# A change to a kernel

A Trainium2 kernel in raw Bass. Each change is traced through the code before it is run; then its result is given, and at the end why.

## The inputs

From the reference program:

~~~python
D_MODEL = 1024
BATCH = 1
SEQ = 256
DEPTH = 1
GRID_W = 64
CTX_LEN = 256
N_HEADS = 6
QK_NOPE_DIM = 128
QK_ROPE_DIM = 64
V_HEAD_DIM = 128
Q_LORA_RANK = 384
KV_LORA_RANK = 256
MLA_WIDTH = N_HEADS * V_HEAD_DIM
FOURIER_GROUPS = 4
FOURIER_GROUP_DIM = 64
FOURIER_WIDTH = FOURIER_GROUPS * FOURIER_GROUP_DIM
MIX_WIDTH = MLA_WIDTH + FOURIER_WIDTH
IN_PROJ_WIDTH = FOURIER_WIDTH + Q_LORA_RANK + KV_LORA_RANK + QK_ROPE_DIM
ROPE_BASE = 10000.0
Q_BLOCK = 128
N_EXPERTS = 32
TOP_K = 4
D_FF = 1024
SWIGLU_LIMIT = 7.0
SWIGLU_ALPHA = 1.702
EXPERT_BLOCK = 128
RMS_EPS = 1e-6
N_MOD = 6
D_A = D_MODEL // 2
GMLP_GROUPS = 4
GMLP_CHUNK = 128
D_B = D_MODEL // 2
CONV_WIDTH = 31
HEAD_DIM = 64
N_HEADS_2 = D_MODEL // 128
D_C = N_HEADS_2 * HEAD_DIM
MOBA_BLOCK = 256
MOBA_TOPK = 3
Q_CHUNK = 128
N_BRANCH = 3
D_BRANCH = 512
W_IN_COLS = 3 * D_A + 3 * D_B + 4 * D_C + N_BRANCH * D_MODEL
ALPHA = (2 * DEPTH) ** 0.25
BETA = (8 * DEPTH) ** -0.25
LN_EPS = 1e-5
DEPTH_3 = 2
N_MOD_3 = 9
def setup_inputs(seed=0):
    out = dict(first_inputs(seed))
    for name, value in second_inputs(seed + 1).items():
        if name != "x":
            out[name + "_2"] = value
    for name, value in third_inputs(seed + 2).items():
        if name != "x":
            out[name + "_3"] = value
    return out
def setup_inputs(seed=0):
    import zlib
    import numpy as np
    out = dict(_drawn_inputs(seed))
    spreads = {}
    factors = {'norm_ffn_post': 2.742,
     'norm_q_lat': 6.343,
     'b_gate': 8.0,
     'b_up': 8.0,
     'b_down': 8.0,
     'mod_b_3': 5.453,
     'norm_g_3': 3.539,
     'pool_scale_3': 6.277,
     'diff_lambda_3': 8.0,
     'diff_subln_g_3': 7.573}
    for name, (base, spread) in spreads.items():
        noise = np.random.default_rng([zlib.crc32(name.encode()), seed]).standard_normal(out[name].shape)
        drawn = base * np.exp(spread * noise) if base else spread * noise
        out[name] = jnp.asarray(drawn.astype(out[name].dtype))
    for name, factor in factors.items():
        out[name] = (out[name] * factor).astype(out[name].dtype)
    return out
~~~

## The kernel

This version passes the check below. Parts that the changes do not touch are left out, as marked.

~~~python
from contextlib import ExitStack, contextmanager
import concourse.bass as bass
import numpy as np
from concourse import mybir
F32 = mybir.dt.float32
F32R = mybir.dt.float32r
I32 = mybir.dt.int32
ALU = mybir.AluOpType
ACT = mybir.ActivationFunctionType
AX = mybir.AxisListType.X
P = 128
D = 1024
SEQ = 256
TT = SEQ // P
# ... lines 15 to 18 left out
H_MLA, NOPE, ROPE, VDIM = 6, 128, 64, 128
# ... lines 20 to 22 left out
E, TOPK, DFF = 32, 4, 1024
# ... lines 24 to 26 left out
ROWS = 4
# ... lines 28 to 32 left out
WINDOWS = (2, 4, 8, 16)
# ... lines 34 to 43 left out
class Signal:
    def __init__(self, nc, name, unit=1):
        self.sem, self.unit = nc.alloc_semaphore(name=name), unit
        self.sent, self.seen, self.turn, self.base = 0, {}, 0, 0
    def up(self):
        self.sent += self.unit
        return self.sem, self.unit
    def own(self, back=0):
        return self.sem, self.turn + (self.sent - back * self.unit)
    def next(self, eng, n=1):
        who = eng.engine
        self.seen[who] = self.seen.get(who, self.base) + n * self.unit
        return self.sem, self.turn + self.seen[who]
# ... lines 57 to 65 left out
        before = [(s.sent, s.seen.get(eng.engine, s.base)) for s, _ in per_turn]
# ... lines 67 to 77 left out
class Core:
    def __init__(self, ctx, nc, ins, out):
        self.nc, self.ins, self.out, self.ctx = nc, ins, out, ctx
# ... lines 81 to 83 left out
        sb = lambda name, shape: ctx.enter_context(nc.sbuf_tensor(name, shape, F32))
        self.stage_signals, self.family_signals = [], {}
        self.x = sb("x", [P, TT, D])
        self.hT = sb("hT", [P, KT, SEQ])
# ... lines 88 to 114 left out
    def column(self, name, at=0, n=1):
        a = self.vec[name] + at
        return self.cols[:, a:a + n]
    def claim(self, pe, b):
        if self.filled[b].sent:
            pe.wait_ge(self.emptied[b].sem, self.filled[b].turn + self.filled[b].sent)
    def read(self, eng, b):
        return self.emptied[b].sem, self.filled[b].turn + self.filled[b].seen[eng.engine]
    def copied(self, pe, *banks):
        for b in banks:
            pe.wait_ge(self.emptied[b].sem, self.filled[b].turn + self.filled[b].sent)
class Stage:
    def __init__(self, core, name, family=None):
        self.core, self.nc, self.name, self.ctx, self.family = core, core.nc, name, ExitStack(), family
# ... lines 129 to 135 left out
    def sb(self, name, shape, dtype=F32):
        return self.ctx.enter_context(self.nc.sbuf_tensor(f"{self.name}_{name}", shape, dtype))
    def sem(self, name, unit=1):
        if self.family is not None and name in self.core.family_signals:
            signal = self.core.family_signals[name]
            signal.base, signal.seen = signal.sent, {}
            return signal
        signal = Signal(self.nc, f"{self.name}_{name}", unit)
        if self.family is not None:
            self.core.family_signals[name] = signal
        self.core.stage_signals.append(signal)
        return signal
# ... lines 148 to 151 left out
class RowTiles:
    def __init__(self, core, st, groups, home):
        self.core, self.tiles = core, []
# ... lines 155 to 160 left out
        for tile, landed, rows, _, group, a in self.tiles:
# ... lines 162 to 169 left out
    def tensor(self, pe, b, first, end):
        at = self.tiles[first][3]
        for tile, landed, rows, column, group, _ in self.tiles[first:end]:
# ... lines 173 to 180 left out
        self.core, self.nc, self.ins = core, core.nc, core.ins
# ... lines 182 to 195 left out
        nc, core = self.nc, self.core
# ... lines 197 to 225 left out
class SideSums:
    def __init__(self, st, w, first, n_pieces, acc, n_turns, slot=None, bias=None):
        self.st, self.rows, self.acc, self.first = st, KT // 2, acc, first
        self.per_turn = n_pieces // n_turns
        self.n_pieces, self.before, self.n_turns = n_pieces, n_pieces % n_turns, n_turns
# ... lines 231 to 241 left out
        self.turn = [(x, self.per_turn) for x in self.loads + self.w_used] + [(self.step, (2 * KT - 2) * self.per_turn)]
    def gpsimd(self, pool, ready=None):
        def load(s, cols):
            self.st.nc.gpsimd.dma_start(self.slot[s][:], self.w[:, s * self.rows:(s + 1) * self.rows, cols])\
                .then_inc(*self.w_in[s].up())
# ... lines 247 to 278 left out
class Norm:
    def __init__(self, st, x, hT, scale=None, shift=None, tag="", normalise=False, xn=None,
                 squared=False):
        self.st, self.x, self.hT, self.scale, self.shift = st, x, hT, scale, shift
        self.normalise, self.squared = normalise or scale is not None, squared
# ... lines 284 to 307 left out
        nc, core = self.st.nc, self.st.core
# ... lines 309 to 342 left out
        nc, core = self.st.nc, self.st.core
# ... lines 344 to 356 left out
    def tensor(self, pe, wait=True):
        nc, core = self.st.nc, self.st.core
# ... lines 359 to 374 left out
class RmsResidual:
    def __init__(self, st, banks, row, y, junk):
        self.st, self.banks, self.row, self.y, self.junk = st, banks, row, y, junk
        self.small = st.sb("post_small", [P, 4, TT])
        self.sq = st.sb("post_sq", [P, TT, 2])
        self.squared, self.total, self.root, self.inv, self.added = [st.sem(f"post_{n}") for n in (
            "squared", "total", "root", "inv", "added")]
    def parts(self):
# ... lines 383 to 385 left out
    def scalar(self, act):
        core, run = self.st.core, self.st.nc.scalar.activation
        core.load_root(act)
        for t, n, b, o in self.parts():
            act.wait_ge(*core.filled[b].next(act))
            run(self.junk[:, t, o], core.bank[b][:], ACT.Square, accum_out=self.sq[:, t, n:n + 1])\
                .then_inc(*self.squared.up())
# ... lines 393 to 397 left out
    def vector(self, dve):
        core, vec, small = self.st.core, self.st.nc.vector, self.small
        for t, n, b, o in self.parts():
            dve.wait_ge(*core.filled[b].next(dve))
            if n == 0:
                dve.wait_ge(*self.squared.next(dve, 2))
# ... lines 404 to 418 left out
def mla(core):
    nc, ins = core.nc, core.ins
    tab = ins["tables"]
    with Stage(core, "mla") as st:
# ... lines 423 to 481 left out
        with Stage(core, "mla_norm") as s0:
# ... lines 483 to 489 left out
            def _(sp):
# ... lines 491 to 495 left out
                for which in range(2):
                    sp.dma_start(brows[which:P:32, :], ins["b_mod"][0:4, :]).then_inc(*brows_in.up())
# ... lines 498 to 563 left out
        with Stage(core, "mla_heads") as s1:
# ... lines 565 to 585 left out
            post = RmsResidual(s1, (3, 4, 5, 6), apost, hidden, ctx_x)
# ... lines 587 to 602 left out
            at = {}
# ... lines 604 to 610 left out
            def free(what):
                return core.emptied[at[what][0]].up()
            def taken(eng, *whats):
                for what in whats:
                    b, n = at[what]
# ... lines 616 to 618 left out
            def _(pe):
                bank = core.bank
                for half in range(2):
                    pe.wait_ge(*w_in_in[half].next(pe))
                    for t in range(TT):
                        for n in range(2):
# ... lines 625 to 627 left out
                            for k in range(4 * half, 4 * half + 4):
                                last = nc.tensor.matmul(bank[b][:, 0:448], core.hT[:, k, t * P:(t + 1) * P],
# ... lines 630 to 646 left out
                for k in range(KT):
                    for s, src in enumerate((core.hT, ctx_hT)):
# ... lines 649 to 723 left out
                def turn(p):
                    taken(pe, ("rope", p))
                    core.claim(pe, 2)
                    fill(nc.tensor.matmul(bank[2][:, SEQ:], table("turn1"), rot[:, 0, :], start=True, stop=True),
                         2, ("turned", p))
# ... lines 729 to 736 left out
                def scores(p):
# ... lines 738 to 741 left out
                    for t in range(TT):
                        mine = slice(t * P, (t + 1) * P)
# ... lines 744 to 747 left out
                        for i in range(2):
                            b, rows = 3 + 2 * i + t, slice(i * ROPE, (i + 1) * ROPE)
# ... lines 750 to 796 left out
                turn(0)
# ... lines 798 to 807 left out
                turn(1)
# ... lines 809 to 814 left out
                turn(2)
# ... lines 816 to 822 left out
                early, late = (0, 1, 2, 3, 6, 7), (4, 5)
                out(0, early)
                values(2)
                out(1, early)
# ... lines 827 to 829 left out
                out(2, early + late)
                out(3, early + late)
# ... lines 832 to 834 left out
            def _(sp):
# ... lines 836 to 853 left out
                sp.dma_start(apost, ins["norm_attn_post"].partition_broadcast(P)).then_inc(*gain_in.up())
# ... lines 855 to 859 left out
                for m in range(2):
                    core.experts_w.load(sp, 0, m)
            @block.vector
            def _(dve):
# ... lines 864 to 892 left out
                for b in (5, 7):
                    src = ready(dve, ("ctx", b))
                    for h in range(2):
                        j = 2 * (b - 4) + h
                        op = vec.tensor_scalar(ctx_hT[:, j, :], src[:, h * SEQ:(h + 1) * SEQ], core.mod1[:, 3, j:j + 1],
                                               core.mod1[:, 2, j:j + 1], ALU.mult, ALU.add)
# ... lines 899 to 986 left out
                vec.tensor_copy(core.mod1[:, 4, :], src[:, 0:KT])
                vec.scalar_tensor_tensor(core.mod1[:, 5, :], src[:, KT:2 * KT], 1.0, pre["norm_ffn_pre"],
# ... lines 989 to 996 left out
                post.vector(dve)
            @block.scalar
            def _(act):
# ... lines 1000 to 1018 left out
                for t in range(TT):
                    src = ready(act, ("px", t, 1))
                    run(px[:, t, 448:], src[:, 0:448], ACT.Copy).then_inc(*free(("px", t, 1)))
                    if t == 0:
                        for b in (4, 6):
                            src = ready(act, ("ctx", b))
                            for h in range(2):
                                j = 2 * (b - 4) + h
                                op = run(ctx_hT[:, j, :], src[:, h * SEQ:(h + 1) * SEQ], ACT.Identity,
                                         scale=core.mod1[:, 3, j:j + 1], bias=core.mod1[:, 2, j:j + 1])
# ... lines 1029 to 1054 left out
                def exponents(p):
                    for i, t in BLOCKS:
                        n = (2 * p + i) * TT + t
                        act.wait_ge(*top.next(act))
                        run(prob[i][:, t, :], core.bank[at["scores", p, i, t][0]][:], ACT.Exp, bias=soft[:, 1, n:n + 1],
# ... lines 1060 to 1084 left out
                take_turned(2)
                for b in (3, 4, 5, 6):
                    core.filled[b].catch_up(act, 1)
                post.scalar(act)
class FirstItem:
    def __init__(self, st):
        self.h_rows = st.sb("h_rows", [P, TT, D])
# ... lines 1092 to 1099 stand in the diff
    return slice(first, first + (P - 1) * ROWS + 1, ROWS)
def route(core, item, gatesT, info, first_slot, expert_of, weights_of, n_items, ends_of, weights):
    nc, ins = core.nc, core.ins
    N = ITEMS + 1
    with Stage(core, "route") as st:
        wr, br = st.sb("wr", [P, KT, E]), st.sb("br", [P, E])
# ... lines 1106 to 1112 stand in the diff
        top8 = st.sb("top8", [P, TT, 8])
        some, need, neg_top, total, inv = [st.sb(n, [P, TT]) for n in ("some", "need", "neg_top", "total", "inv")]
        rounds, ends, past = [st.sb(n, [P, E]) for n in ("rounds", "ends", "past")]
        over_by = st.sb("over_by", [P, E, 4])
        column = st.sb("column", [P, 3])
        diagonal = st.sb("diagonal", [P, 2, N])
        owner = st.sb("owner", [P, N])
        step, topped, exped, gated, masked, chosen, listed = [st.sem(n) for n in (
            "step", "topped", "exped", "gated", "masked", "chosen", "listed")]
        logits_copied, x_copied, xs_done = st.sem("logits_copied"), st.sem("x_copied"), st.sem("xs_done")
        by_expert = lambda a: a.rearrange("p t e -> p e t")
        block = st.block()
        @block.sync
        def _(sp):
            table = lambda name, n: ins["tables"][:, AT[name]:AT[name] + n]
            sp.dma_start(wr[:], ins["w_router"].rearrange("(k p) n -> p k n", p=P)).then_inc(*w_in.up())
            sp.dma_start(br[:], ins["b_router"].partition_broadcast(P)).then_inc(*b_in.up())
# ... lines 1130 to 1140 stand in the diff
            norm.tensor(pe, wait=False)
            pe.wait_ge(*w_in.next(pe))
            core.claim(pe, 4)
            for k in range(KT):
                if k % 2 == 0:
                    core.copied(pe, k // 2)
                last = nc.tensor.matmul(bank[4][0:E, 0:SEQ], wr[:, k, :], core.hT[:, k, :],
# ... lines 1148 to 1150 left out
            pe.wait_ge(*logits_copied.next(pe))
# ... lines 1152 to 1155 left out
            for t in range(TT):
                for n in range(2):
                    b = 2 * t + n
                    core.claim(pe, b)
                    for j in range(4):
                        last = nc.tensor.transpose(bank[b][:, j * P:(j + 1) * P],
                                                   core.hT[:, 4 * n + j, t * P:(t + 1) * P], core.ident[:])
# ... lines 1163 to 1179 left out
            for t in range(TT):
                for n in range(2):
                    last = nc.tensor.matmul(bank[7][n * SLOTS:(n + 1) * SLOTS, :], item.choice[:, t, :],
                                            item.h_rows[:, t, n * 512:(n + 1) * 512], start=t == 0, stop=t == TT - 1)
# ... lines 1184 to 1190 left out
            for j in range(4):
                last = nc.tensor.transpose(bank[7][:, j * P:(j + 1) * P], item.x_rows[:, adjacent(j)], core.ident[:])
# ... lines 1193 to 1196 left out
        def _(act):
            run = nc.scalar.activation
            norm.scalar(act)
            def take(n):
                for b in (2 * n, 2 * n + 1):
                    act.wait_ge(*core.filled[b].next(act))
                    run(item.h_rows[:, n, b % 2 * 512:(b % 2 + 1) * 512], core.bank[b][:], ACT.Copy)\
# ... lines 1204 to 1214 left out
            run(item.x_rows[:], core.bank[7][:], ACT.Copy).then_inc(*core.emptied[7].up())
            act.wait_ge(*core.emptied[7].own())
            act.sem_inc(x_copied.up()[0], 1)
            act.wait_ge(*core.filled[7].next(act))
            run(item.xs[:], core.bank[7][:], ACT.Copy).then_inc(*core.emptied[7].up())
        @block.vector
        def _(dve):
# ... lines 1222 to 1227 left out
            norm.vector(dve)
# ... lines 1229 to 1232 left out
            dve.sem_inc(logits_copied.up()[0], 1)
# ... lines 1234 to 1269 left out
            for t in range(TT):
                op = vec.tensor_scalar(item.choice[:, t, :], item.slot_no[:, 0:SLOTS], info[:, 0, t:t + 1], None,
# ... lines 1272 to 1293 left out
            vec.tensor_scalar(owner[:], core.bank[4][:, 0:N], E - 1.0, None, ALU.min).then_inc(*core.emptied[4].up())
            dve.wait_ge(*core.read(dve, 4))
            vec.tensor_copy(weights_of[:], owner[:]).then_inc(*step.up())
class ExpertWeights:
    def __init__(self, st):
        self.nc, self.ins, self.parts = st.nc, st.core.ins, KT // ROWS
        self.all = st.sb("raw", [P, 3 * self.parts * ROWS * D])
# ... lines 1301 to 1308 stand in the diff
        self.nc.sync.dma_start(to, source.rearrange("o (p k) n -> p (o k) n", p=P)).then_inc(landed, 16)
    def load(self, sp, which, m, free=None):
        for q in range(self.parts):
            p = self.parts * m + q
# ... lines 1313 to 1323 stand in the diff
    PIECES = 3 * PARTS
    raw, landed = weights.raw, weights.landed
# ... lines 1326 to 1332 stand in the diff
        residual_of_y = RmsResidual(st, range(4), post, y, h_rows)
        post_ready = st.sem("post_ready")
        cur = st.sb("cur", [P, 2 * KT + 3 * TT + 2])
        LEAST = E
        items = nc.values_load(n_items[0:1, 0:1], min_val=LEAST, max_val=ITEMS)
        sem = lambda n: st.sem(n).sem
        used = [sem(f"used{i}") for i in range(PIECES)]
        g_copied, u_copied, y_copied = [sem(f"{n}_copied") for n in "guy"]
        g_turned, u_turned = sem("g_turned"), sem("u_turned")
# ... lines 1342 to 1349 left out
        G, U, Y, X = 4, 5, 6, 7
        turned = lambda b: core.bank[b][:].rearrange("p (j h s) -> p j h s", h=2, s=SLOTS)
        tiles = lambda a: a[:].rearrange("p (j h s) -> p j h s", h=2, s=SLOTS)
        def after(eng, semaphore, count):
            if not (isinstance(count, int) and count <= 0):
                eng.wait_ge(semaphore, count)
        def number(eng):
            return eng.value_load(n_items[0:1, 0:1], min_val=LEAST, max_val=ITEMS)
        def expert_at(eng, e):
            at = weights_of[0:1, e:e + 1] if isinstance(e, int) else weights_of[0:1, bass.ds(e, 1)]
            return eng.value_load(at, min_val=0, max_val=E - 1)
        def ended(eng, e):
            at = ends_of[0:1, e:e + 1] if isinstance(e, int) else ends_of[0:1, bass.ds(e, 1)]
# ... lines 1363 to 1404 stand in the diff
                        kt = ROWS * q + k
                        for h in range(2):
                            last = nc.tensor.matmul(bank[b][h * HALF:(h + 1) * HALF, :], stationary(kt),
                                                    raw[p][:, k, h * C:(h + 1) * C], start=kt == 0, stop=kt == KT - 1)
                    last.then_inc(used[p], 1)
            def gate(e, expert, q):
                product(expert, 0, G, lambda kt: tiles(xs)[:, kt % 4, kt // 4, :], [q])
            def up(e, expert):
                after(pe, u_taken, e)
                product(expert, 1, U, lambda kt: tiles(xs)[:, kt % 4, kt // 4, :])
            def down(expert, q):
                product(expert, 2, Y, lambda kt: tiles(act_s)[:, kt % 4, kt // 4, :], [q])
            def turn(count, rows, copied, b, done):
                after(pe, copied, count)
                for j in range(4):
                    last = nc.tensor.transpose(bank[b][:, j * P:(j + 1) * P], rows[:, adjacent(j)], core.ident[:])
                last.then_inc(done, 1)
            def gather(e):
                after(pe, choice_ready, e)
                after(pe, xs_ready, e - 1)
                for t in range(TT):
                    for n in range(2):
                        last = nc.tensor.matmul(bank[X][n * HALF:(n + 1) * HALF, :], choice[:, t, :],
                                                h_rows[:, t, n * C:(n + 1) * C], start=t == 0, stop=t == TT - 1)
# ... lines 1429 to 1435 left out
            def scatter(e, end=False):
                after(pe, spread_ready, e + 1)
                after(pe, y_copied, e + 1)
                for t in range(TT):
                    for h in range(2):
                        rows = slice(h * HALF, (h + 1) * HALF)
                        op = nc.tensor.matmul(bank[2 * t + h][:], spread[rows, t * P:(t + 1) * P], ys[rows, :],
                                              start=False, stop=end)
                        if end:
                            op.then_inc(*core.filled[2 * t + h].up())
            after(pe, xs_ready, 0)
            first = expert_at(pe, 0)
            for q in range(PARTS):
                gate(0, first, q)
            gather(1)
            up(0, first)
            turn(1, g_rows, g_copied, G, g_turned)
            turn(1, x_rows, x_copied, X, x_turned)
            turn(1, u_rows, u_copied, U, u_turned)
            pe.wait_ge(*item.bias_in.next(pe))
            for t in range(TT):
                for h in range(2):
                    core.claim(pe, 2 * t + h)
                    nc.tensor.matmul(bank[2 * t + h][:], gatesT[:, t * P:(t + 1) * P], bd[:, h * C:(h + 1) * C],
                                     start=True, stop=False)
            with pe.Fori(1, items) as e:
                after(pe, xs_ready, e)
                after(pe, g_taken, e)
                expert = expert_at(pe, e)
                for q in range(PARTS):
                    gate(e, expert, q)
# ... lines 1467 to 1471 left out
                turn(e + 1, g_rows, g_copied, G, g_turned)
                spreading(e - 1, Y, y_copied, e)
                up(e, expert)
                turn(e + 1, x_rows, x_copied, X, x_turned)
                turn(e + 1, u_rows, u_copied, U, u_turned)
# ... lines 1477 to 1481 left out
            for q in range(PARTS):
# ... lines 1483 to 1486 left out
        def _(act):
# ... lines 1488 to 1494 left out
            def take_y(e):
                after(act, used[PIECES - 1], e + 1)
                run(ys[:], bank[Y][:], ACT.Copy).then_inc(y_copied, 1)
            def take_g(e):
                after(act, used[PARTS - 1], e + 1)
                run(g_rows[:], bank[G][:], ACT.Copy).then_inc(g_copied, 1)
            def take_u(e):
                take_rows(e + 1)
                after(act, used[2 * PARTS - 1], e + 1)
                run(u_rows[:], bank[U][:], ACT.Copy).then_inc(u_copied, 1)
# ... lines 1505 to 1509 left out
            with act.Fori(1, items) as e:
# ... lines 1511 to 1517 left out
        def _(dve):
            bank, vec = core.bank, nc.vector
            def choose(e, at):
                after(dve, gathered, e - 1)
                for t in range(TT):
                    op = vec.tensor_scalar(choice[:, t, :], slot_no[:, 0:SLOTS], at[:, t:t + 1], None, ALU.is_equal)
# ... lines 1524 to 1527 left out
            bias = lambda name, mine: core.cols[:, bass.ds(mine * KT + core.vec[name], KT)]
            def owner(e, more=0):
                at = slice(e + more, e + more + 1) if isinstance(e, int) else bass.ds(e + more, 1)
                return dve.value_load(expert_of[0:1, at], min_val=0, max_val=E - 1 + more)
# ... lines 1532 to 1535 left out
            def expert(e, first):
# ... lines 1537 to 1542 left out
                vec.tensor_copy(cur[:, RANK:NEXT], row(info[:, bass.ds(mine, 1), :])).then_inc(own, 1)
                vec.tensor_copy(cur[:, NEXT:START], row(info[:, bass.ds(following, 1), 0:TT])).then_inc(own, 1)
                vec.tensor_copy(cur[:, START:], first_slot[:, e:e + 2] if first else first_slot[:, bass.ds(e, 2)])\
# ... lines 1546 to 1558 left out
                after(dve, g_turned, e + 1)
                vec.tensor_tensor(tiles(gate), turned(G), wide(cur[:, 0:KT]), ALU.add).then_inc(g_taken, 1)
# ... lines 1561 to 1572 left out
            expert(0, True)
            with dve.Fori(1, items) as e:
                expert(e, False)
            dve.wait_ge(*item.post_in.next(dve))
            vec.tensor_tensor(post[:], post[:], core.gate1[:, 1, :], ALU.mult).then_inc(*post_ready.up())
# ... lines 1578 to 1580 left out
def experts(core):
    nc, ins = core.nc, core.ins
    with Stage(core, "experts") as st:
        gatesT = st.sb("gatesT", [E, SEQ])
        y = core.hT[:].rearrange("p k n -> p (k n)").rearrange("p (t n) -> p t n", t=TT)
        info = st.sb("info", [P, E + 1, 2 * TT])
        first_slot = st.sb("first_slot", [P, ITEMS + 1])
        expert_of, weights_of = [st.sb(n, [P, ITEMS + 1], I32) for n in ("expert_of", "weights_of")]
        n_items = st.sb("n_items", [P, 1], I32)
        ends_of = st.sb("ends_of", [P, E], I32)
# ... lines 1591 to 1596 stand in the diff
def second(core):
    nc, ins = core.nc, core.ins
    tab = ins["tables"]
    with Stage(core, "second") as st:
        pT = core.big
        A_U, A_V, A_G, B_VAL, B_GLU, B_G, C_Q, C_K, C_V, C_G, MERGE = range(0, 44, 4)
        tiles = lambda a, n=4: pT[:, a:a + n, :]
# ... lines 1604 to 1607 left out
        ring = core.ring
        w_k = [ring[:, s, :].rearrange("p (k n) -> p k n", k=KT) for s in range(2)]
        w_out = [ring[:, s, :].rearrange("p (k n) -> p k n", k=4) for s in range(2)]
# ... lines 1611 to 1629 left out
        mixedT = core.hT
        slot_in = core.slot_in
        consts_in, branch_in, out_in, ln_in = [st.landed(n) for n in ("consts_in", "branch_in", "out_in", "ln_in")]
        norm = Norm(st, core.x, core.hT)
        S = {n: st.sem(n) for n in ("padded", "sig_glu", "conv", "silu_a", "silu_b", "silu_c", "var", "dev",
                                       "av_ready", "step", "z_ready", "neg_top", "exped", "prob_ready",
                                       "centred", "squared", "chan_var", "chan_dev", "scaled", "cv_ready", "yb_ready",
# ... lines 1637 to 1642 left out
        def _(sp):
            sp.dma_start(brow, ins["mod_b_3_row"][2 * D:3 * D].partition_broadcast(P)).then_inc(*brow_in.up())
            sp.dma_start(sg[:], ins["sg_w_2"].rearrange("g t s -> t g s")).then_inc(*consts_in.up())
            for i, name in enumerate(("v_ln_g_2", "v_ln_b_2", "sg_b_2")):
                sp.dma_start(rows[:, i, :], ins[name].partition_broadcast(P)).then_inc(*consts_in.up())
# ... lines 1648 to 1651 left out
            with turns(sp, W2 // 1024 - 1, (slot_in[0], 1), (slot_in[1], 1), (core.filled[1], 1),
                       (core.filled[3], 1)) as i:
                for s in range(2):
                    sp.wait_ge(*core.filled[1 + 2 * s].next(sp))
                    sp.dma_start(w_k[s], w_in[:, :, bass.ds(i * 1024 + (1024 + s * 512), 512)])\
# ... lines 1657 to 1667 left out
            for i, name in enumerate(("ln_g_2", "ln_b_2")):
                sp.dma_start(ln_rows[:, i, :], ins[name].partition_broadcast(P)).then_inc(*ln_in.up())
# ... lines 1670 to 1672 left out
        def _(pe):
            bank = core.bank
            norm.tensor(pe)
            def project(count, between=lambda b: None):
                with turns(pe, count, (slot_in[0], 1), (slot_in[1], 1), *[(core.filled[b], 1) for b in range(4)]):
                    for s in range(2):
                        pe.wait_ge(*slot_in[s].next(pe))
                        for q in range(2):
                            b = 2 * s + q
                            core.claim(pe, b)
                            for f in (2 * q, 2 * q + 1):
                                for k in range(KT):
                                    last = nc.tensor.matmul(bank[b][:, (f % 2) * SEQ:(f % 2 + 1) * SEQ],
                                                            w_k[s][:, k, f * P:(f + 1) * P], core.hT[:, k, :],
# ... lines 1687 to 1756 left out
            pe.wait_ge(*S["squared"].next(pe))
# ... lines 1758 to 1810 left out
        def _(act):
            bank, run = core.bank, nc.scalar.activation
            norm.scalar(act)
            def take(first, count, func):
                with turns(act, count, *[(core.filled[b], 1) for b in range(4)],
                           *[(core.emptied[b], 1) for b in range(4)]) as i:
                    for b in range(4):
                        act.wait_ge(*core.filled[b].next(act))
                        run(pT[:, bass.ds(i * 8 + (first + 2 * b), 2), :],
# ... lines 1820 to 1839 left out
            run(glu[:, :, 0:SEQ], tiles(B_GLU), ACT.Square).then_inc(*S["squared"].up())
# ... lines 1841 to 1860 left out
        def _(dve):
# ... lines 1862 to 1871 left out
            norm.vector(dve)
# ... lines 1873 to 2002 left out
            for t in range(TT):
                for n in range(2):
                    b, o = 2 * t + n, slice(n * 512, (n + 1) * 512)
# ... lines 2006 to 2013 left out
                for n in range(2):
                    o = slice(n * 512, (n + 1) * 512)
# ... lines 2016 to 2019 left out
class FfnWeights:
# ... lines 2021 to 2023 left out
        self.ins = core.ins
# ... lines 2025 to 2030 left out
    def slots(layer, which):
        return (0, 1) if which == 0 else (1, 0)
    def load_gu(self, sp, layer, which, s, at):
        w_gu = self.ins["ffn_w_gu_3"][layer, which].rearrange("(k p) n -> p k n", p=P)
        for m in range(2):
            sp.dma_start(self.wgu[:, s, m], w_gu[:, :, at(m * DFF3)]).then_inc(*self.gu_in[s].up())
    def load_wd(self, sp, layer, which, s, at):
        sp.dma_start(self.wd[:, s], self.ins["ffn_w_down_3"][layer, which][at(0), :]
                     .rearrange("(f p) n -> p f n", p=P)).then_inc(*self.wd_in[s].up())
    def step(self, n):
        return lambda o: slice(o + n * self.F, o + (n + 1) * self.F)
    def first_steps(self, sp, layer, which):
        for n, s in enumerate(self.slots(layer, which)):
            self.load_gu(sp, layer, which, s, self.step(n))
            self.load_wd(sp, layer, which, s, self.step(n))
class Seven:
    ORDER = ("p1", "p2", "p4", "p5", "p6", "p7", "p3")
    HALF = KT // 2
    def __init__(self, st, hT, turned, sums):
        self.st, self.nc, self.hT, self.t, self.s = st, st.nc, hT, turned, sums
        self.t_ready, self.summed, self.p1_ready = [st.sem(n) for n in ("t_ready", "summed", "p1_ready")]
        self.step = st.sem("seven_step")
    def vector_tokens(self, dve):
        core, half = self.st.core, self.HALF
        for b in range(4):
            dve.wait_ge(*core.emptied[b].ahead(1))
        b11, b12 = self.hT[:, 0:half, 0:P], self.hT[:, 0:half, P:]
        b21, b22 = self.hT[:, half:, 0:P], self.hT[:, half:, P:]
# ... lines 2059 to 2076 left out
    def tensor(self, pe, w, first):
        core, half, t, s, hT = self.st.core, self.HALF, self.t, self.s, self.hT
# ... lines 2079 to 2105 left out
        core = self.st.core
# ... lines 2107 to 2110 left out
        core, vec, step = self.st.core, self.nc.vector, self.step
# ... lines 2112 to 2134 left out
def ffn(core, layer, which, scale, shift, gate, beside=None, following=None, early=None, finish=()):
    nc, ins = core.nc, core.ins
    F = FfnWeights.F
    steps = DFF3 // F
    weights = core.ffn_weights
    wgu, wd, gu_in, wd_in = weights.wgu, weights.wd, weights.gu_in, weights.wd_in
    A, B = weights.slots(layer, which)
    with Stage(core, f"ffn{layer}{which}", "ffn") as st:
# ... lines 2143 to 2145 left out
        norm = Norm(st, core.x, core.hT, scale, shift,
                    xn=weights.spare[:, 0:TT * D].rearrange("p (t n) -> p t n", t=TT), squared=True)
# ... lines 2148 to 2163 left out
        def _(pool):
            if pool_row is not None:
                (gate_row, own), = [(g, o) for _, _, g, o in finish if o is not None]
                nc.gpsimd.dma_start(pool_row[:], own.partition_broadcast(P)).then_inc(*pool_row_in.up())
# ... lines 2168 to 2174 left out
        def _(sp):
            if early:
                early(sp)
            def load(s, at, to=(layer, which), down_used=None):
                sp.wait_ge(*core.filled[7].next(sp))
                weights.load_gu(sp, *to, s, at)
                sp.wait_ge(*(down_used or wd_used.next(sp)))
                weights.load_wd(sp, *to, s, at)
# ... lines 2183 to 2191 left out
        def _(pe):
            bank = core.bank
            norm.tensor(pe, wait=False)
            def up(s, first=False):
                pe.wait_ge(*gu_in[s].next(pe, 2))
                seven.tensor(pe, wgu[:, s], first)
# ... lines 2198 to 2258 left out
        def _(act):
# ... lines 2260 to 2276 left out
            for i, (part, _, gate_row, own) in enumerate(finish):
# ... lines 2278 to 2281 left out
                for h in range(2):
# ... lines 2283 to 2285 left out
                    if own is not None:
                        act.wait_ge(*core.read(act, b_of(n)))
                        act.sem_inc(raw_gate.up()[0], 1)
# ... lines 2289 to 2292 left out
        def _(dve):
# ... lines 2294 to 2324 left out
            for part, to, *_ in finish:
# ... lines 2326 to 2329 left out
                vec.tensor_copy(by_half(core.mod3[:, to, 2 * part, :]), columns[:, 0, 0]).then_inc(*step.up())
# ... lines 2331 to 2335 left out
class SevenDown:
    STRASSEN = 9
    BANK = {"p1": 0, "p2": 1, "p3": 2, "p4": 3, "p5": 4, "p6": 5, "p7": 6}
    OUT = (7, 0, 1, 5)
    def __init__(self, st, act, slots, landed, of_act, of_weights, scratch):
        self.st, self.nc, self.act, self.slots, self.landed = st, st.nc, act, slots, landed
        self.s, self.t, self.scratch = of_act, of_weights, scratch
        self.combined, self.used = st.sem("down_combined"), st.sem("down_used")
        self.p1_copied, self.step = st.sem("down_p1_copied"), st.sem("down_step")
        self.steps = act.shape[1]
    def parts(self, n):
# ... lines 2347 to 2349 left out
    def combine(self, dve, n):
# ... lines 2351 to 2356 left out
        if n >= 2:
            dve.wait_ge(*self.used.next(dve))
# ... lines 2359 to 2367 left out
    def tensor(self, pe, n):
        core, bank = self.st.core, self.st.core.bank
# ... lines 2370 to 2372 left out
        for name, left, right in (("p1", a(0, 0), b(0, 0)), ("p2", a(1, 0), b(1, 0)), ("p6", s[1], t[1]),
# ... lines 2374 to 2376 left out
            at = self.BANK[name]
# ... lines 2378 to 2380 left out
            if n == self.STRASSEN - 1:
                last.then_inc(*core.filled[at].up())
        if n < self.STRASSEN - 1:
            last.then_inc(*self.used.up())
    def tensor_rest(self, pe):
        core = self.st.core
# ... lines 2387 to 2389 left out
        for i, at in enumerate(self.OUT):
# ... lines 2391 to 2397 left out
            last.then_inc(*core.filled[at].up())
    def scalar(self, act):
        core = self.st.core
# ... lines 2401 to 2404 left out
        core, vec = self.st.core, self.nc.vector
# ... lines 2406 to 2438 left out
def ffn_late(core, layer, which, scale, shift, gate, early):
    nc, ins = core.nc, core.ins
    F = FfnWeights.F
    steps = DFF3 // F
    weights = core.ffn_weights
    wgu, wd, gu_in = weights.wgu, weights.wd, weights.gu_in
    A, B = weights.slots(layer, which)
    with Stage(core, f"ffn{layer}{which}", "ffn") as st:
# ... lines 2447 to 2449 left out
        ring = core.ring[:].rearrange("p s n -> p (s n)")
        u = ring[:, 4096:4096 + 6 * P].rearrange("p (i m n) -> p i m n", i=3, m=2)
        of_act = ring[:, 4864:4864 + 8 * P].rearrange("p (s i n) -> p s i n", s=2, i=4)
        norm = Norm(st, core.x, core.hT, scale, shift,
                    xn=weights.spare[:, 0:TT * D].rearrange("p (t n) -> p t n", t=TT), squared=True)
# ... lines 2455 to 2469 left out
        def _(sp):
# ... lines 2471 to 2488 left out
            for n in (7, 8, 9):
                sp.wait_ge(*down.used.next(sp))
                load_down(n)
        @block.tensor
        def _(pe):
            norm.tensor(pe, wait=False)
            def up(s, first=False):
                pe.wait_ge(*gu_in[s].next(pe, 2))
                seven.tensor(pe, wgu[:, s], first)
# ... lines 2498 to 2569 left out
def residual(core, dve, gate, junk, added, banks=range(4)):
# ... lines 2571 to 2578 left out
class PoolTables:
    def __init__(self, core, st):
        self.core, self.ins = core, core.ins
        G = len(WINDOWS)
        self.means, self.means_in = st.sb("pool_means", [P, TT, G, SEQ]), st.landed("means_in")
    def load(self, sp):
        G = len(WINDOWS)
        sp.dma_start(self.means[:], self.ins["tables"][:, AT["means"]:AT["means"] + TT * G * SEQ]
                     .rearrange("p (t g n) -> p t g n", t=TT, g=G)).then_inc(*self.means_in.up())
def pool_mixer(core, tables_of_pool, scale, shift, gate):
    nc, ins = core.nc, core.ins
    G = len(WINDOWS)
    with Stage(core, "pool") as st:
# ... lines 2592 to 2595 left out
        norm = Norm(st, core.x, dT, scale, shift, squared=True)
# ... lines 2597 to 2610 left out
        def _(pe):
# ... lines 2612 to 2614 left out
            pe.wait_ge(*norm.normed.next(pe, TT))
# ... lines 2616 to 2654 left out
def diff_attention(core, first_qk, qk_in, scale, shift, gate):
    nc, ins = core.nc, core.ins
    SC = DH3 ** -0.5
    with Stage(core, "diff") as st:
        wv = core.big[:].rearrange("p a b -> p (a b)")[:, 0:8192].rearrange("p (k n) -> p k n", k=KT)
        ring = core.ring[:].rearrange("p s n -> p (s n)")
# ... lines 2661 to 2666 left out
        turn = st.sb("turn", [P, P])
# ... lines 2668 to 2675 left out
        norm = Norm(st, core.x, core.hT, scale, shift, xn=ring[:, 5120:7168].rearrange("p (t n) -> p t n", t=TT),
                    squared=True)
# ... lines 2678 to 2680 left out
        S = {n: st.sem(n) for n in ("turned", "lam_sum", "lam_exp", "neg_top", "prob_ready", "o_taken", "o_sq",
                                       "o_mean", "o_root", "o_ready", "step", "added", "exped")}
# ... lines 2683 to 2689 left out
        def _(sp):
            for i, name in enumerate(("cos3", "sin3")):
                sp.dma_start(cs[:, i, :], ins["tables"][:, AT[name]:AT[name] + SEQ]).then_inc(*small_in.up())
            sp.dma_start(turn[:], ins["tables"][:, AT["turn3"]:AT["turn3"] + P]).then_inc(*small_in.up())
# ... lines 2694 to 2703 left out
        def _(pe):
            bank = core.bank
            norm.tensor(pe, wait=False)
# ... lines 2707 to 2891 left out
        def _(dve):
# ... lines 2893 to 2932 left out
            def take_o(h):
# ... lines 2934 to 2940 left out
                dve.sem_inc(S["o_taken"].up()[0], 1)
# ... lines 2942 to 3015 left out
def third(core):
    w = core.ins["mod_w_3"]
    with Stage(core, "third") as st:
# ... lines 3019 to 3021 left out
        with Stage(core, "pool_tables") as s1:
            tables_of_pool = PoolTables(core, s1)
            with Stage(core, "layer0") as s0:
                sums = s0.sb("sums", [P, 6 * PIECE])
                ffn(core, 0, 0, *part(0, 0), (w[0], 3, 6, sums, b_row(0)), following=(0, 1),
                    early=tables_of_pool.load,
# ... lines 3028 to 3045 left out
        def load_gain(sp):
            sp.dma_start(gain[:], core.ins["final_g_3"].partition_broadcast(P)).then_inc(*gain_in.up())
# ... lines 3048 to 3059 left out
    nc, ins = core.nc, core.ins
    with Stage(core, "first") as st:
        core.mod1, core.gate1 = st.sb("mod1", [P, 6, KT]), st.sb("gate1", [P, 2, D])
        core.cpad = st.sb("cpad", [P, KT, 32])
        core.experts_w = ExpertWeights(st)
# ... lines 3065 to 3068 left out
        core = Core(ctx, nc, ins, out)
# ... lines 3070 to 3079 left out
def tables():
# ... lines 3081 to 3089 left out
    turn = np.zeros((ROPE, ROPE))
# ... lines 3091 to 3105 left out
    first, last = [np.stack([np.clip(n + o * w // 2, 0, SEQ) for w in WINDOWS]) for o in (-1, 1)]
# ... lines 3107 to 3113 left out
    c64, s64, turn = np.ones((DH3, SEQ)), np.zeros((DH3, SEQ)), np.zeros((DH3, DH3))
# ... lines 3115 to 3145 left out
    arrays, ins = {}, {}
# ... lines 3147 to 3163 left out
~~~

## The check

Each version is built for the chip and then run in the instruction-level simulator with its race detector on. The run must end, and the outputs must be finite and agree with the reference within bounds. A version can fail by a data race, a semaphore race, a deadlock, NaN or inf, wrong values, a read of memory that it has not written, or a refusal by the build. The simulator fills memory that was never written with NaN and refuses most reads of bytes that still belong to an earlier tile.

## Change 1, to the kernel above

~~~diff
--- before.py
+++ after.py
@@ -1092,8 +1092,8 @@
         self.choice = st.sb("choice", [P, TT, SLOTS])
         self.x_rows, self.xs = st.sb("x_rows", [P, 512]), st.sb("xs", [P, KT * SLOTS])
         self.slot_no = st.sb("slot_no", [P, 2 * SLOTS])
-        self.bd = st.sb("bd", [E, D])
         self.post = st.sb("post", [P, D])
+        self.bd = self.post[0:E, :]
         self.bias_in, self.post_in = st.landed("bias_in"), st.landed("post_in")
 def adjacent(j):
     first = j // ROWS * ROWS * P + j % ROWS
@@ -1106,7 +1106,8 @@
         upper, row = st.sb("upper", [P, P]), st.sb("row", [P, 5])
         row_no, over = row[:, 0:1], row[:, 1:5]
         w_in, b_in, small_in = st.landed("w_in"), st.landed("b_in"), st.landed("small_in")
-        norm = Norm(st, core.x, core.hT, core.mod1[:, 5, :], core.mod1[:, 4, :], squared=True)
+        norm = Norm(st, core.x, core.hT, core.mod1[:, 5, :], core.mod1[:, 4, :], squared=True,
+                    xn=weights.early[:, 0:TT * D].rearrange("p (t n) -> p t n", t=TT))
         logitT = st.sb("logitT", [E, SEQ])
         logit, above, equal, rank, mask, expo, slot, gates = [st.sb(n, [P, TT, E]) for n in (
             "logit", "above", "equal", "rank", "mask", "expo", "slot", "gates")]
@@ -1130,11 +1131,12 @@
             sp.dma_start(upper[:], table("upper", P)).then_inc(*small_in.up())
             sp.dma_start(item.slot_no[:], table("slot", 2 * SLOTS)).then_inc(*small_in.up())
             sp.dma_start(row[:], table("row", 5)).then_inc(*small_in.up())
-            sp.dma_start(item.bd[:], ins["b_down"]).then_inc(*item.bias_in.up())
+            sp.dma_start(item.bd, ins["b_down"]).then_inc(*item.bias_in.up())
             weights.load(sp, 0, 2)
-            for q in range(weights.parts):
-                weights.stage_gate(sp, 1, q)
-            sp.dma_start(item.post[:], ins["norm_ffn_post"].partition_broadcast(P)).then_inc(*item.post_in.up())
+            for p in range(weights.parts):
+                weights.stage(sp, 1, p)
+            sp.wait_ge(*logits_copied.next(sp))
+            weights.stage(sp, 1, weights.parts)
         @block.tensor
         def _(pe):
             bank = core.bank
@@ -1301,8 +1303,8 @@
         self.raw = [self.all[:, i * ROWS * D:(i + 1) * ROWS * D].rearrange("p (k n) -> p k n", n=D)
                     for i in range(3 * self.parts)]
         self.landed = [st.sem(f"landed{i}").sem for i in range(3 * self.parts)]
-        self.staged = [st.sem(f"gate_staged{q}").sem for q in range(self.parts)]
-        self.home = [st.sem(f"gate_home{q}").sem for q in range(self.parts)]
+        self.staged = [st.sem(f"staged{p}").sem for p in range(self.parts + 1)]
+        self.home = [st.sem(f"home{p}").sem for p in range(self.parts + 1)]
     def load_part(self, sp, which, m, q, to, landed):
         which = which if not isinstance(which, int) else slice(which, which + 1)
         source = self.ins[("w_gate", "w_up", "w_down")[m]][which, ROWS * q * P:ROWS * (q + 1) * P, :]
@@ -1313,11 +1315,13 @@
             if free is not None:
                 free(p)
             self.load_part(sp, which, m, q, self.raw[p][:], self.landed[p])
-    def stage_gate(self, sp, which, q):
-        to = self.ring[:, q, :].rearrange("p (k n) -> p k n", n=D)
-        self.load_part(sp, which, 0, q, to, self.staged[q])
-    def bring_home(self, pool, q):
-        return self.nc.gpsimd.tensor_copy(self.raw[q].rearrange("p k n -> p (k n)"), self.ring[:, q, :])
+    def room(self, p):
+        return self.ring[:, p, :] if p < self.parts else self.early[:]
+    def stage(self, sp, which, p):
+        to = self.room(p).rearrange("p (k n) -> p k n", n=D)
+        self.load_part(sp, which, p // self.parts, p % self.parts, to, self.staged[p])
+    def bring_home(self, pool, p):
+        return self.nc.gpsimd.tensor_copy(self.raw[p].rearrange("p k n -> p (k n)"), self.room(p))
 def experts_tiled(core, item, y, gatesT, info, first_slot, expert_of, weights_of, n_items, ends_of, weights):
     nc, ins = core.nc, core.ins
     PARTS, C, HALF = KT // ROWS, 512, 64
@@ -1326,7 +1330,8 @@
     with Stage(core, "tiled") as st:
         h_rows, choice, x_rows, xs, slot_no, bd, post = (item.h_rows, item.choice, item.x_rows, item.xs, item.slot_no,
                                                           item.bd, item.post)
-        g_rows, u_rows, ys = [st.sb(n, [P, C]) for n in ("g_rows", "u_rows", "ys")]
+        g_rows, ys = [st.sb(n, [P, C]) for n in ("g_rows", "ys")]
+        u_rows = g_rows
         gate, up, sig, act_s = [st.sb(n, [P, KT * SLOTS]) for n in ("gate", "up", "sig", "act_s")]
         gated = st.sb("gated", [P, TT, 2 * SLOTS])
         spread = st.sb("spread", [P, SEQ])
@@ -1363,42 +1368,51 @@
             return eng.value_load(at, min_val=1, max_val=ITEMS)
         @block.sync
         def _(sp):
-            def load(e, m):
+            def at(e):
+                return slice(e, e + 1) if isinstance(e, int) else bass.ds(e, 1)
+            def load(e, last, p):
+                sp.wait_ge(used[p], last)
+                weights.load_part(sp, at(e), p // PARTS, p % PARTS, raw[p][:], landed[p])
+            def stage(e, p):
+                sp.wait_ge(weights.home[p], e)
+                weights.stage(sp, at(e), p)
+            with sp.Fori(1, E - 1) as e:
                 last = ended(sp, e - 1)
-                which = slice(e, e + 1) if isinstance(e, int) else bass.ds(e, 1)
-                weights.load(sp, which, m, lambda p: sp.wait_ge(used[p], last))
-            with sp.Fori(1, E - 1) as e:
-                load(e, 1)
-                for q in range(PARTS):
-                    sp.wait_ge(weights.home[q], e + 1)
-                    weights.stage_gate(sp, bass.ds(e + 1, 1), q)
-                load(e, 2)
-            for m in (1, 2):
-                load(E - 1, m)
-            for q in range(PARTS):
-                sp.wait_ge(weights.home[q], E)
+                load(e, last, PARTS + 1)
+                for p in range(PARTS):
+                    stage(e + 1, p)
+                last = ended(sp, e - 1)
+                for p in range(2 * PARTS, PIECES):
+                    load(e, last, p)
+                stage(e + 1, PARTS)
+            sp.dma_start(post[:], ins["norm_ffn_post"].partition_broadcast(P)).then_inc(*item.post_in.up())
+            last = ended(sp, E - 2)
+            for p in range(PARTS + 1, PIECES):
+                load(E - 1, last, p)
+            for p in range(PARTS):
+                sp.wait_ge(weights.home[p], E)
             core.first_w_in_2(sp)
-        room = [sem(f"gate_room{q}") for q in range(PARTS)]
+        room = [sem(f"room{p}") for p in range(PARTS + 1)]
         @block.gpsimd
         def _(pool):
-            for q in range(PARTS):
-                pool.wait_ge(landed[q], 16)
-                pool.sem_inc(weights.home[q], 1)
+            for p in range(PARTS + 1):
+                pool.wait_ge(landed[p], 16)
+                pool.sem_inc(weights.home[p], 1)
             with pool.Fori(1, E) as e:
                 last = ended(pool, e - 1)
-                for q in range(PARTS):
-                    pool.wait_ge(weights.staged[q], 16 * e)
-                    pool.wait_ge(used[q], last)
-                    pool.sem_inc(room[q], 1)
-                    weights.bring_home(pool, q).then_inc(weights.home[q], 1)
+                for p in range(PARTS + 1):
+                    pool.wait_ge(weights.staged[p], 16 * e)
+                    pool.wait_ge(used[p], last)
+                    pool.sem_inc(room[p], 1)
+                    weights.bring_home(pool, p).then_inc(weights.home[p], 1)
         @block.tensor
         def _(pe):
             bank = core.bank
             def product(expert, m, b, stationary, parts=range(PARTS)):
                 for q in parts:
                     p = PARTS * m + q
-                    if m == 0:
-                        pe.wait_ge(weights.home[q], expert + 1)
+                    if p <= PARTS:
+                        pe.wait_ge(weights.home[p], expert + 1)
                     else:
                         pe.wait_ge(landed[p], 16 * expert + 16)
                     for k in range(ROWS):
@@ -1591,6 +1605,7 @@
         weights = core.experts_w
         item = FirstItem(st)
         core.ring = weights.ring = core.hold("ring", [P, 2, 4096])
+        weights.early = st.sb("early", [P, ROWS * D])
         route(core, item, gatesT, info, first_slot, expert_of, weights_of, n_items, ends_of, weights)
         core.slot_in = [Signal(nc, f"slot_in{s}", 16) for s in range(2)]
         experts_tiled(core, item, y, gatesT, info, first_slot, expert_of, weights_of, n_items, ends_of, weights)
~~~

### Trace

1. The hunks, in order.
   - FirstItem: `bd` becomes `self.post[0:E, :]`, partitions 0-31 of `post`.
   - route: the norm's `xn` moves into `weights.early[:, 0:TT * D]`. `sp` drops the `post` load and stages pieces 0 and 1, waits on `logits_copied`, then stages piece 2.
   - ExpertWeights: `staged` and `home` grow from 2 to 3 entries. `room(p)` picks `ring[:, p, :]` or `early`.
   - tiled: `u_rows = g_rows`.
   - tiled `sp`, `pool` and PE: piece 2 (first half of `w_up`) goes through `early`, `staged[2]` and `home[2]`. The `post` load moves behind the sp loop.
   - experts: `early` is allocated, `[P, 4096]` fp32.

2. Constants: `range(4 * half, 4 * half + 4)` over two halves gives KT = 8, so PARTS = 8 // 4 = 2 and PIECES = 6. Pieces 0, 1 are gate, 2, 3 up, 4, 5 down. In `experts`, `weights.early` is set before `route(...)` is called, so the name exists at its first use. TT * D = 2048 elements, inside the 4096.

3. Is `bd` overwritten by `post` while the bias matmuls read it? The `bd` DMA lands under `bias_in`, and PE waits `pe.wait_ge(*item.bias_in.next(pe))` before the matmuls with `bd[:, h * C:(h + 1) * C]`. The `post` DMA comes after the sp loop, trips e = 1..30. At e = 1, `load(e, last, p)` for p = 4, 5 waits `used[p]` up to `ended(sp, 0)`, at least 1. `used[4]` and `used[5]` are raised only by `down`, which is absent from the PE prologue as printed, so the first increment follows the bias matmuls in PE's program. The Trainium skill's TensorE page says matmuls start and complete in program order, so that increment covers the bias reads. DVE reads `post` only after `dve.wait_ge(*item.post_in.next(dve))`. Both users are ordered, and the 32-partition slice at partition 0 matches `gatesT`, which is `[E, SEQ]`.

4. Is `early` filled by the DMA while `xn` is still in use? `xn` feeds `norm.tensor(pe, wait=False)`. The logits matmuls come later on PE, and DVE issues `dve.sem_inc(logits_copied.up()[0], 1)` after taking the logits. `sp` waits `logits_copied.next(sp)`, value 1, before `weights.stage(sp, 1, weights.parts)`. PE also waits on that signal, and both waits are `>=`, so neither consumes it. The later h_rows transposes read `core.hT`, not `xn`. No use of `xn` after that point is printed.

5. Counts for piece 2. Expert 0's piece 2 lands in `landed[2]` as 16 through the earlier `core.experts_w.load(sp, 0, m)`, m = 1. `pool` then sets `home[2]` to 1, and PE for expert 0 waits `home[2] >= 1`. For e = 1, `staged[2]` is 16 from route; `pool` waits `16 * e` = 16 and `used[2] >= ended(0)`, copies, and `home[2]` becomes 2, which is what PE waits for expert 1. At sp trip e = 1, `stage(2, 2)` waits `home[2] >= 2`, so `early` has been read before it is refilled. At trip 30, `stage(31, 2)` waits `home[2] >= 31`. The last copy gives 32, and PE waits 32. The values agree.

6. Can this order of waits form a cycle? Trip e of `sp` loads piece 3 after `used[3] >= ended(e - 1)`, then stages 0 and 1 of e + 1 after `home >= e + 1`. It then waits for `used[4]` and `used[5]` at `ended(e - 1)`. The last `down` of expert e - 1 may sit behind `gate` of expert e on PE, which needs `home[0]` and `home[1]` at e + 1, staged in the trip before. Piece 2 of expert e was also staged in the trip before, or in route. `pool` goes 0, 1, 2, and `used[2]` comes from an `up` already issued. No cycle appears. The tail loads pieces 3, 4, 5 of expert 31 behind `ended(30)`, and the final wait `home[p] >= E` for p = 0, 1 protects the ring before `core.first_w_in_2(sp)`.

7. The operands of the copy: GpSimd's `tensor_copy` goes SBUF to SBUF, 4096 elements each side, so no PSUM is touched. Space in tiled grows by 16 KiB for `early`, less 4 KiB (`bd`) and 2 KiB (`u_rows`). The total cannot be formed because many allocations are left out.

8. Now `u_rows = g_rows`, a `[P, 512]` buffer. The steady loop first. PE in trip e: `gate(e, ...)`, then `turn(e + 1, g_rows, ...)`, then `up(e, expert)`, then `turn(e + 1, u_rows, ...)`. ACT writes g under `after(act, used[PARTS - 1], e + 1)`, that is `used[1]`, which `gate(e)` raises after the previous trip's `turn` of u. ACT writes u under `used[3] >= e + 1`, which `up(e)` raises after this trip's `turn` of g. With PE completing in order, each write follows the earlier read, so the loop body closes.

9. The prologue has another order. PE runs `gate(0, first, q)`, `gather(1)`, `up(0, first)`, and only then `turn(1, g_rows, g_copied, G, g_turned)`, `turn(1, x_rows, ...)`, `turn(1, u_rows, ...)`. Here `up(0)` stands before the transposes that read `g_rows`.

10. What ACT does for item 0. `take_g(0)` waits `used[1] >= 1`, writes `g_rows` and raises `g_copied` to 1. `take_u(0)` calls `take_rows(1)`, then `after(act, used[2 * PARTS - 1], e + 1)`, that is `used[3] >= 1`, and runs the copy into `u_rows`, the same bytes. `used[3]` reaches 1 when `up(0)` completes, and PE's four transposes from `g_rows` are still to be issued at that moment. Nothing printed in `take_u` waits on `g_turned`.

11. Could `take_rows(1)` carry such an order? Its body is left out. Its subject is `x_rows` in bank X, filled by `gather(1)`, which also precedes `turn(1, g_rows, ...)`. A wait on the gather would not cover the g transposes. ACT's call order in lines 1505 to 1509 is also left out: a sigmoid of item 0 placed between `take_g(0)` and `take_u(0)` would wait on DVE's gate, hence on `g_turned`. No printed line shows that, and the diff adds no wait on ACT and does not move `up(0)` on PE.

12. Consequence with the printed waits: after `up(0)` completes, ACT's write of u into `g_rows` and PE's transposes of g from it run side by side. `turn` waits `g_copied >= 1`, already true, and so does not hold PE back until u has been written, while `used[3]` does not hold ACT back until g has been turned. This is a read and a write of the same SBUF bytes on two engines with no semaphore between them. Wrong gate values for item 0 could follow, but the race detector sees the unordered pair first.

13. Weighing. The staging counts, the shared `bd` and `post`, and `early` under `xn` all close on printed waits. The shared `g_rows` closes in the loop but not in the prologue, where `up(0)` comes before the g transposes. The one reservation is ACT's hidden prologue order; space is a lesser doubt. The forecast is a data race on `g_rows` between ACT's `take_u(0)` and PE's first `turn`.

Verdict before the run: it fails with a data race (chance of passing: 25 in 100).

### Result

The version failed with a data race.

~~~text
RaceCondition: Single-core race (core 0)
WRITE(tiled_g_rows) without proper synchronization with prior op READ(tiled_g_rows) which is PE instruction #523, but this WRITE is only synchronized with PE instructions through #522.
Prior Instruction I-1721 :  PE Matmult wait:S[tiled_g_copied]>=1 out=[dt.float32@bank4_set:[[512, 128], [1, 128]]] in=[dt.float32@ident_set:[[128, 128], [1, 128]], dt.float32@tiled_g_rows_set:[[512, 128], [4, 128]]] start_tensor_calc=True stop_tensor_calc=True is_transpose=True tile_size=(128, 128) tile_position=(0, 0) 
Current Instruction I-1976 : ACT Activation wait:S[tiled_used3]>=1 out=[dt.float32@tiled_g_rows_set:[[512, 128], [1, 512]]] in=[dt.float32@bank5_set:[[512, 128], [1, 512]], 0, 1, 0] func=ActivationFunctionType.Copy  update:S[tiled_u_copied]++1
~~~

## Trying a fix

Steps 9 to 12 found it: I-1976 is `take_u(0)`, whose `used3` wait covers PE through #522, the end of `up(0, first)`; #523 is a later g transpose. `u_rows = g_rows` set it off. The repair must put those transposes before `up(0)`, as in the loop.

~~~diff
--- before.py
+++ after.py
@@ -1463,6 +1463,6 @@
                 gate(0, first, q)
             gather(1)
+            turn(1, g_rows, g_copied, G, g_turned)
             up(0, first)
-            turn(1, g_rows, g_copied, G, g_turned)
             turn(1, x_rows, x_copied, X, x_turned)
             turn(1, u_rows, u_copied, U, u_turned)
~~~

`used[3]` now rises behind the transposes of g, so `take_u(0)` may overwrite the buffer. No count changes. The new wait of PE on `g_copied` before `up(0)` needs only `used[1]`, already raised by the gate, unless ACT's left-out prologue waits on `up(0)` first, which is unlikely. The later use of `early` and `post`, hidden by the first fault, closes on printed waits; a hidden reader remains the main risk. Chance of passing: 87 in 100.

The patched version passed the check.

The run confirms that turning g before `up(0, first)` closes the race, and the check reported no second fault behind it; the patched version was not run on a chip. It cures the fault: the reads of g now precede the increment that admits u. All of change 1 stays. Given up is an overlap: `up(0, first)` now waits behind `g_copied`. The forecast's word on ACT's prologue order was a guess at left-out lines. The transposes did not have to move, as the try said they must: a wait of ACT on `g_turned` before the copy into `u_rows` would order the same pair; it was not run.

## Why change 1 failed

A second write into shared bytes has to be ordered after the last read of the first content. The Trainium skill's TensorE page says that matmuls start and complete in program order, so an increment on a matmul covers the reads issued up to it and none after it. Before the change `u_rows` had its own buffer.

A chip has the same unordered write and read: the skill's overview calls unsynchronised access to the same memory a real hazard. Item 0's gate rows could be wrong there; not run.

The trace in hindsight. The forecast was right. Steps 9, 10 and 12 decided it and hold; step 8 rightly closed the loop.

Step 11 left open two hidden places, `take_rows` and ACT's call order; the result settles both, since neither ordered ACT behind the g transposes. The build went through, which settles the space doubt of step 7. Step 3 rested on the prologue "as printed", which stands whole but for the end of `gather`; step 4 leans on the left-out lines of `Norm`, so step 13, and the try after it, say too much where they have `early` close on printed waits. The patched version passed, so the check found no fault in either place.

To carry over. When two buffers are merged, check the prologue as well as the loop: in both, the second write must be ordered after the first content's last read.
